# A change to a kernel

A Trainium2 kernel in Tile for eight cores. Each change is traced through the code before it is run; then its result is given, and at the end why.

## The inputs

From the reference program:

~~~python
D_MODEL = 1024
BATCH = 1
SEQ = 512
DEPTH = 2
N_MIXERS = 2
N_RWKV_LAYERS = (DEPTH + 1) // 2
N_ATTN_LAYERS = DEPTH // 2
RWKV_HEAD_SIZE = 64
RWKV_HEADS = D_MODEL // RWKV_HEAD_SIZE
RWKV_DECAY_LORA = max(32, int(round(1.8 * D_MODEL ** 0.5 / 32)) * 32)
RWKV_AAA_LORA = max(32, int(round(1.8 * D_MODEL ** 0.5 / 32)) * 32)
RWKV_MV_LORA = max(32, int(round(1.3 * D_MODEL ** 0.5 / 32)) * 32)
RWKV_GATE_LORA = max(32, int(round(0.6 * D_MODEL ** 0.8 / 32)) * 32)
RWKV_LN_EPS = 64e-5
ATTN_HEAD_DIM = 64
ATTN_HEADS = D_MODEL // ATTN_HEAD_DIM
DILATION_PAIRS = ((128, 1), (512, 4), (2048, 16))
N_GROUPS = len(DILATION_PAIRS)
BAND_BLOCK = max(w // d for w, d in DILATION_PAIRS)
NUM_BUCKETS = 32
MAX_DISTANCE = max(w for w, _ in DILATION_PAIRS)
NEG_INF = -1e30
D_FF = -(-8 * D_MODEL // (3 * 256)) * 256
RMS_EPS = 1e-6
kernel_name = "hybrid_rwkv7_dilated_attn_trunk"
~~~

The reference program's inputs, by name, type and shape, before any split over the cores:

~~~text
x: bfloat16 [1, 512, 1024]
mix_norm: bfloat16 [2, 1024]
ffn_norm: bfloat16 [2, 1024]
ffn_w_in: bfloat16 [2, 1024, 5632]
ffn_w_out: bfloat16 [2, 2816, 1024]
rwkv_mu: bfloat16 [1, 6, 1024]
rwkv_w_rkv: bfloat16 [1, 3, 1024, 1024]
rwkv_w0: bfloat16 [1, 1024]
rwkv_w1: bfloat16 [1, 1024, 64]
rwkv_w2: bfloat16 [1, 64, 1024]
rwkv_a0: bfloat16 [1, 1024]
rwkv_a1: bfloat16 [1, 1024, 64]
rwkv_a2: bfloat16 [1, 64, 1024]
rwkv_v0: bfloat16 [0, 1024]
rwkv_v1: bfloat16 [0, 1024, 32]
rwkv_v2: bfloat16 [0, 32, 1024]
rwkv_g1: bfloat16 [1, 1024, 160]
rwkv_g2: bfloat16 [1, 160, 1024]
rwkv_k_k: bfloat16 [1, 1024]
rwkv_k_a: bfloat16 [1, 1024]
rwkv_r_k: bfloat16 [1, 1024]
rwkv_ln_w: bfloat16 [1, 1024]
rwkv_ln_b: bfloat16 [1, 1024]
rwkv_w_o: bfloat16 [1, 1024, 1024]
attn_w_qkv: bfloat16 [1, 1024, 9216]
attn_q_gain: bfloat16 [1, 3, 64]
attn_k_gain: bfloat16 [1, 3, 64]
attn_w_o: bfloat16 [1, 1024, 1024]
rel_bias: bfloat16 [32, 48]
~~~

## The kernel

This version passes the check below. Parts that the changes do not touch are left out, as marked.

~~~python
import math
import ml_dtypes
import numpy as np
import concourse.bass as bass
from concourse import mybir
from concourse.kernels.custom_comms import mesh
A8 = ("core_a", "core_b", "hbm")
RG = [list(range(8))]
BF = mybir.dt.bfloat16
F32 = mybir.dt.float32
HF = mybir.dt.float16
AF = mybir.ActivationFunctionType
OP = mybir.AluOpType
AX = mybir.AxisListType
NEG = -1e30
T = 512
AGP, AGR, A2A = "R p f -> S p R f", "R p f -> S (R p) f", "R p S f -> S p R f"
DUMP = None
def input_shard_spec():
    return {
        "ffn_w_out": (None, A8, None),
        "rwkv_w_rkv": (None, None, None, A8),
# ... lines 23 to 25 left out
        "rwkv_a2": (None, None, A8),
        "rwkv_g2": (None, None, A8),
        "rwkv_k_k": (None, A8),
        "rwkv_k_a": (None, A8),
        "rwkv_r_k": (None, A8),
        "rwkv_ln_w": (None, A8),
        "rwkv_ln_b": (None, A8),
        "rwkv_w_o": (None, None, A8),
        "attn_w_o": (None, None, A8),
    }
def _bucket(dist):
    dist = np.asarray(dist)
    f = np.log(np.maximum(dist, 1).astype(np.float32) / np.float32(16)) / np.float32(math.log(128.0)) * np.float32(16)
    large = np.minimum(16 + f.astype(np.int32), 31)
    return np.where(dist < 16, dist, large)
# ... lines 41 to 71 left out
def kernel(tc, ins, outs):
    nc = tc.nc
    V, S, G, PE = nc.vector, nc.scalar, nc.gpsimd, nc.tensor
    out = outs[0]
    pid = nc.sync.partition_id()
    vpid = V.partition_id()
    cm_np, oh_np, fm_np = _constants()
# ... lines 79 to 82 left out
    with (
        tc.sbuf_pool(name="sb", bufs=1) as sb,
        tc.psum_pool(name="pp", bufs=8) as pp,
        tc.tile_pool(name="dr", bufs=1, space=bass.MemoryType.DRAM) as dr,
        tc.manual_schedule(engines={mybir.EngineType.Activation, mybir.EngineType.PE, mybir.EngineType.DVE, mybir.EngineType.Pool}),
    ):
        cur = [sb]
        def tl(name, shape, dt=BF, tag=None, bufs=None, pool=None):
            return (pool or cur[0]).tile(shape, dt, name=name, tag=tag or name, bufs=bufs)
        phase = tc.sbuf_pool(name="pa", bufs=1)
        pa = phase.__enter__()
        def ps(name, shape=(128, 512), dt=F32):
            return pp.tile(list(shape), dt, name=name, tag="ps")
        def ld(t, src, eng=None):
            (eng or nc.sync).dma_start(out=t, in_=src)
        def dump(name, ap):
            if DUMP == name:
                n, w = ap.shape[0], ap.shape[1]
                d = tl("dump", [n, w])
                V.tensor_copy(out=d[:], in_=ap)
                nc.sync.dma_start(out=out[0, 0:n, 0:w], in_=d[:])
        def dump2(name, a, b):
            if DUMP == name:
                d = tl("dump", [128, 512])
                V.tensor_copy(out=d[:, 0:256], in_=a)
                V.tensor_copy(out=d[:, 256:512], in_=b)
                nc.sync.dma_start(out=out[0, 0:128, 0:512], in_=d[:])
        HS = [slice(0, 256), slice(256, 512)]
        def table(name):
            S.preload_act_table_set(name)
        LNEXP, TANH, SILU = "natural_log_exp_and_others", "exp_and_others", "silu_and_others"
# ... lines 114 to 116 left out
        idh = tl("idh", [128, 128], HF)
        x = ins["x"][0]
        xt = []
        for i in range(4):
            if i == 2:
                mu = tl("mu", [128, 6, 8], pool=pa)
                ld(mu[:], ins["rwkv_mu"][0].rearrange("a (p k) -> p a k", k=8))
                g0 = tl("g0", [128, 8])
                ld(g0[:], ins["mix_norm"][0].rearrange("(p k) -> p k", k=8))
            t = tl(f"xt{i}", [128, 1024], pool=pa)
            ld(t[:], x[128 * i:128 * i + 128, :])
            xt.append(t)
            if i == 0:
                ld(idh[:], id_d[:, :])
        cm = tl("cm", [128, 6 * 128 + 256])
        ident, rev, bones, center, o64, r1024 = [cm[:, 128 * i:128 * i + 128] for i in range(6)]
        su, iu, sl, i64 = [cm[:, 768 + 64 * i:832 + 64 * i] for i in range(4)]
        w1, a1, g1 = [tl(n, [128, 8, w], pool=pa) for n, w in (("w1", 64), ("a1", 64), ("g1", 160))]
        wr = tl("wr", [128, 3, 8, 128], pool=pa)
        def load_wr(i):
            ld(wr[:, i], ins["rwkv_w_rkv"][0, i].rearrange("(p k) n -> p k n", k=8))
        load_wr(1)
        for t, n in ((w1, "rwkv_w1"), (a1, "rwkv_a1"), (g1, "rwkv_g1")):
            ld(t[:], ins[n][0].rearrange("(p k) n -> p k n", k=8))
        load_wr(0)
        load_wr(2)
        def load_in(l):
            w = tl(f"wi{l}", [128, 2, 8, 352], pool=sb if l == 0 else None)
            for j in range(2):
                ld(w[:, j], ins["ffn_w_in"][l, :, bass.ds(pid * 352 + 2816 * j, 352)].rearrange("(k p) n -> p k n", p=128))
            return w
        def load_out(l):
            wo = tl(f"wfo{l}", [128, 3, 1024], pool=sb if l == 0 else None)
            for m in range(3):
                n = min(128, 352 - 128 * m)
                ld(wo[0:n, m], ins["ffn_w_out"][l, 128 * m:128 * m + n, :])
            return wo
        names = ("rwkv_w0", "rwkv_a0", "rwkv_k_k", "rwkv_k_a", "rwkv_r_k", "rwkv_ln_w", "rwkv_ln_b")
        vb = tl("vb", [128, 7])
        vf = tl("vecf", [128, 7], F32)
        vec = {n[5:]: vf[:, i:i + 1] for i, n in enumerate(names)}
        for i, n in enumerate(names):
            ld(vb[:, i:i + 1], ins[n][0].rearrange("(p o) -> p o", o=1))
        w2 = tl("w2", [64, 128], pool=pa)
        ld(w2[:], ins["rwkv_w2"][0])
        a2 = tl("a2", [64, 128], pool=pa)
        ld(a2[:], ins["rwkv_a2"][0])
        ld(cm[:], cm_d[:, :])
        gainf = tl("gainf", [128, 3, 8], F32)
        todo = []
        def chore(n):
            for _ in range(n):
                if todo:
                    w, gi, k = todo.pop(0)
                    V.tensor_scalar(out=w[:, :, k], in0=w[:, :, k], scalar1=gainf[:, gi, k:k + 1], scalar2=None, op0=OP.mult)
        def fold(w, gi, eng, ks=range(8)):
            for k in ks:
                eng.tensor_scalar(out=w[:, :, k], in0=w[:, :, k], scalar1=gainf[:, gi, k:k + 1], scalar2=None, op0=OP.mult)
        def const(name, val, dt=F32, shape=(128, 1)):
            t = tl(name, list(shape), dt)
            G.memset(t[:], val)
            return t
        eps6 = const("eps6", 1e-6)
        epsln = const("epsln", 64e-5)
        epskk = const("epskk", 9 * math.log(2.0))
        eps12 = const("eps12", 1e-12)
        one1 = const("one1", 1.0, BF)
        epsr = const("epsr", 1e-6 / 1024, BF, (8, 128))
        rm2 = const("rm2", 1.0, BF, (128, 512))
        G.memset(rm2[:].rearrange("p (c t) -> p c t", t=64)[:, :, 0:1], 0.0)
        cur[0] = pa
        def warm(n):
            scratch = ps("scratch")
            for _ in range(n):
                PE.matmul(scratch[:], rmask[:, 0:128], rmask[:], start=True, stop=True)
        def fill(n):
            scratch = ps("scratch", (128, 256))
            for _ in range(n):
                PE.matmul(scratch[:], rmask[:, 0:128], rmask[:, 0:256], start=True, stop=True)
        gm = tl("gm", [128, 6, 8], F32)
        G.tensor_tensor(out=gm[:], in0=mu[:], in1=g0[:].unsqueeze(1).to_broadcast([128, 6, 8]), op=OP.mult)
        gn = tl("gn", [128, 6, 8], F32)
        G.tensor_tensor(out=gn[:], in0=g0[:].unsqueeze(1).to_broadcast([128, 6, 8]), in1=gm[:], op=OP.subtract)
        g0b = tl("g0b", [128, 8, 64], HF)
        G.tensor_copy(out=g0b[:], in_=g0[:].unsqueeze(2).to_broadcast([128, 8, 64]))
        mub = [tl(f"mub{i}", [128, 8, 64], HF) for i in range(3)]
        for i in range(3):
            G.tensor_tensor(out=mub[i][:], in0=g0b[:], in1=mu[:, 3 + i].unsqueeze(2).to_broadcast([128, 8, 64]), op=OP.mult)
        warm(7)
        ssq = tl("ssq", [128, 4, 2], F32)
        ssqb = [tl(f"ssqb{i}", [128, 1], F32) for i in range(4)]
        rs0 = tl("rs0", [128, 4], F32)
        hT = tl("hT", [128, 8, 513], HF)
        G.memset(hT[:, :, 0:1], 0.0)
        junk = [tl(f"junk{i}", [128, 1024], BF) for i in range(2)]
        def sumsq(i):
            S.activation(out=junk[0][:, 0:512], in_=xt[i][:, 0:512], func=AF.Square, scale=1.0 / 32, accum_out=ssq[:, i, 0:1])
            V.scalar_tensor_tensor(out=junk[1][:, 0:512], in0=xt[i][:, 512:1024], scalar=1.0 / 1024, in1=xt[i][:, 512:1024], op0=OP.mult, op1=OP.mult, accum_out=ssqb[i][:])
            V.tensor_scalar(out=ssqb[i][:], in0=ssqb[i][:], scalar1=1e-6, scalar2=None, op0=OP.add)
        def scales(i):
            S.activation(out=rs0[:, i:i + 1], in_=ssq[:, i, 0:1], func=AF.Ln, bias=ssqb[i][:])
            S.activation(out=rs0[:, i:i + 1], in_=rs0[:, i:i + 1], func=AF.Exp, scale=-0.5)
        dgs, trps = [None] * 4, {}
        def diag(i):
            dgs[i] = tl(f"dg{i}", [128, 128], HF)
            V.tensor_scalar(out=dgs[i][:], in0=idh[:], scalar1=rs0[:, i:i + 1], scalar2=None, op0=OP.mult)
        def flip(i):
            for j in range(2):
                p = trps[i, j] = ps("trp", (128, 4, 128))
                for k in range(4):
                    PE.matmul(p[:, k], xt[i][:, 4 * j + k::8], dgs[i][:], start=True, stop=True)
        def land(i, j):
            o = hT[:, 4 * j:4 * j + 4, 1 + 128 * i:129 + 128 * i]
            if j == 0:
                S.activation(out=o, in_=trps[i, j][:], func=AF.Copy)
            else:
                V.tensor_copy(out=o, in_=trps[i, j][:])
        sumsq(0)
        scales(0)
        sumsq(1)
        diag(0)
        flip(0)
        scales(1)
        sumsq(2)
        diag(1)
        flip(1)
        land(0, 0)
        scales(2)
        land(0, 1)
        diag(2)
        flip(2)
        sumsq(3)
        land(1, 0)
        scales(3)
        land(1, 1)
        diag(3)
        flip(3)
        for i in (2, 3):
            land(i, 0)
            land(i, 1)
        wrs = [tl("wrm", [128, 3, 8, 128], HF), tl("wrn", [128, 3, 8, 128], HF)]
        def scale_k(i, eng, j, k):
            t, gg = wrs[1 - j], (gn, gm)[j]
            eng.tensor_scalar(out=t[:, i, k], in0=wr[:, i, k], scalar1=gg[:, i, k:k + 1], scalar2=None, op0=OP.mult)
        def scale_w(i, eng, which=(0, 1)):
            for j in which:
                t, gg = wrs[1 - j], (gn, gm)[j]
                for k in range(8):
                    if eng is S:
                        S.activation(out=t[:, i, k], in_=wr[:, i, k], func=AF.Copy, scale=gg[:, i, k:k + 1])
                    else:
                        eng.tensor_scalar(out=t[:, i, k], in0=wr[:, i, k], scalar1=gg[:, i, k:k + 1], scalar2=None, op0=OP.mult)
        scale_w(1, S, (0,))
        scale_w(1, G, (1,))
        table(TANH)
        ho = tl("ho", [128, 8, 65], HF)
        V.tensor_copy(out=ho[:], in_=hT[:, :, bass.ds(vpid * 64, 65)])
        xx = tl("xx", [128, 8, 64], HF)
        V.tensor_tensor(out=xx[:], in0=ho[:, :, 0:64], in1=ho[:, :, 1:65], op=OP.subtract)
        hog = tl("hog", [128, 8, 64], HF)
        V.tensor_tensor(out=hog[:], in0=ho[:, :, 1:65], in1=g0b[:], op=OP.mult)
        xm = []
        for i in range(3):
            t = tl(f"xm{i}", [128, 8, 64], HF)
            V.tensor_tensor(out=t[:], in0=xx[:], in1=mub[i][:], op=OP.mult)
            V.tensor_tensor(out=t[:], in0=t[:], in1=hog[:], op=OP.add)
            xm.append(t)
        def mix_part(p, i, ks, hooks={}):
            for k in ks:
                PE.matmul(p[:], wrs[k < 8][:, i, k % 8], hT[:, k % 8, (k < 8):512 + (k < 8)], start=(k == 0), stop=(k == 15))
                if k + 1 in hooks:
                    hooks[k + 1]()
        pl = [ps("pl", (128, 2, 64)) for _ in range(2)]
        def lora(parts):
            for o, n, t, w, c in ((0, 64, xm[0], w1, 0), (1, 64, xm[1], a1, 0), (2, 128, xm[2], g1, 0), (3, 32, xm[2], g1, 128))[parts]:
                for k in range(8):
                    PE.matmul(pl[o // 2][0:n, o % 2], w[:, k, c:c + n], t[:, k], start=(k == 0), stop=(k == 7))
        pk_ = ps("prkv")
        mix_part(pk_, 1, range(16), {8: lambda: lora(slice(0, 2))})
        V.tensor_copy(out=vf[:], in_=vb[:])
        hv = tl("hv", [128, 4], F32)
        V.tensor_scalar(out=hv[:, 0:1], in0=vec["w0"], scalar1=0.5, scalar2=None, op0=OP.mult)
        V.tensor_scalar(out=hv[:, 1:2], in0=vec["a0"], scalar1=0.5, scalar2=None, op0=OP.mult)
        V.tensor_scalar(out=hv[:, 2:3], in0=vec["k_a"], scalar1=0.5, scalar2=None, op0=OP.mult)
        V.tensor_scalar(out=hv[:, 3:4], in0=vec["k_a"], scalar1=-0.5, scalar2=1.0, op0=OP.mult, op1=OP.add)
        for k in range(8):
            scale_k(0, V, 0, k)
        hwa_s = tl("hwa_s", [64, 2, 64], HF)
        S.activation(out=hwa_s[:, 0], in_=pl[0][0:64, 0], func=AF.Tanh)
        S.activation(out=hwa_s[:, 1], in_=pl[0][0:64, 1], func=AF.Copy)
        sg = tl("sg", [128, 2, 64], F32)
        G.memset(sg[:], 0.0)
        hg_s = tl("hg_s", [128, 2, 64], HF)
        for k in range(6):
            scale_k(0, V, 1, k)
        hwa = tl("hwa", [64, 8, 2, 64], HF)
        hgx = tl("hgx", [128, 8, 2, 64], HF)
        hw, ha, hga, hgb = hwa[:, :, 0], hwa[:, :, 1], hgx[:, :, 0], hgx[0:32, :, 1]
        pat = "R p a f -> S p R a f"
        bh = tc.collective(replica_groups=RG, shared_outs=[hwa[:], hgx[:]], sems=2)
        cc = bh.__enter__()
        cc.wait_inc(cc.sems[0], cc.remote_dma_broadcast_einops(hwa[:], hwa_s[:], remote_sem=cc.sems[0], repeat=pat), acquire=[hwa[:]])
        ex = tl("ex", [128, 8, 66], BF)
        G.memset(ex[:, :, 0:2], 1.0)
        def copy_s(name, p):
            t = tl(name, [128, 512], HF)
            S.activation(out=t[:], in_=p[:], func=AF.Copy)
            return t
        k_ = copy_s("kf", pk_)
        kks = tl("kks", [128, 512], HF)
        V.tensor_scalar(out=kks[:], in0=k_[:], scalar1=vec["k_k"], scalar2=None, op0=OP.mult)
        sq = tl("sq", [128, 512], BF)
        V.tensor_tensor(out=sq[:], in0=kks[:], in1=kks[:], op=OP.mult)
        hk = {}
        def rates():
            pw = ps("pw")
            PE.matmul(pw[:].rearrange("p (r t) -> p r t", t=64), w2[:], hw, start=True, stop=True)
            pa_ = ps("pa")
            PE.matmul(pa_[:].rearrange("p (r t) -> p r t", t=64), a2[:], ha, start=True, stop=True)
            lora(slice(2, 4))
            tw = tl("tw", [128, 512], F32, tag="xt0")
            S.activation(out=tw[:], in_=pw[:], func=AF.Tanh, scale=0.5, bias=hv[:, 0:1])
            ta = tl("ta", [128, 512], HF)
            S.activation(out=sg[:, 0], in_=pl[1][:, 0], func=AF.Tanh, scale=0.5)
            S.activation(out=sg[0:32, 1], in_=pl[1][0:32, 1], func=AF.Tanh, scale=0.5)
            S.activation(out=ta[:], in_=pa_[:], func=AF.Tanh, scale=0.5, bias=hv[:, 1:2])
            hk["tw"], hk["ta"] = tw, ta
        def lengths():
            pk = ps("pk")
            PE.matmul(pk[:], bones, sq[:], start=True, stop=True)
            hk["pk"] = pk
        rates()
        tw, ta = hk["tw"], hk["ta"]
        table(LNEXP)
        c0 = 0.5 * math.exp(-0.5)
        ldc = tl("ldc", [128, 512], F32, tag="xt1")
        V.tensor_scalar(out=ldc[:], in0=tw[:], scalar1=-c0, scalar2=-c0, op0=OP.mult, op1=OP.add)
        V.tensor_scalar(out=hg_s[:], in0=sg[:], scalar1=0.5, scalar2=0.5, op0=OP.mult, op1=OP.add)
        cc.wait_inc(cc.sems[1], cc.remote_dma_broadcast_einops(hgx[:], hg_s[:], remote_sem=cc.sems[1], repeat=pat), acquire=[hgx[:]])
        bh.__exit__(None, None, None)
        scale_w(2, G)
        token = tl("token", [1, 8], HF)
        first = nc.sync.dma_start(out=token[:], in_=hgx[0:1, 0, 0, 0:8])
        cur[0] = sb
        with tc.issue_after(first.ins if hasattr(first, "ins") else first):
            gains = tl("gains", [128, 3, 8], pool=sb)
            for i, gsrc in enumerate((ins["ffn_norm"][0], ins["mix_norm"][1], ins["ffn_norm"][1])):
                ld(gains[:, i], gsrc.rearrange("(k p) -> p k", p=128))
            wi0 = load_in(0)
            g2a = tl("g2a", [128, 128], pool=pa)
            ld(g2a[:], ins["rwkv_g2"][0, 0:128])
            g2b = tl("g2b", [32, 128], pool=pa)
            ld(g2b[:], ins["rwkv_g2"][0, 128:160])
            xs = tl("xs", [128, 4, 128], pool=pa)
            ld(xs[:], x[:, bass.ds(pid * 128, 128)].rearrange("(i p) d -> p i d", p=128))
            wo0 = tl("wo0", [128, 8, 128], pool=sb)
            ld(wo0[:], ins["rwkv_w_o"][0].rearrange("(k p) n -> p k n", p=128))
            wq = tl("wq", [128, 9, 8, 128])
            for j in range(9):
                ld(wq[:, j], ins["attn_w_qkv"][0, :, bass.ds(pid * 128 + 1024 * j, 128)].rearrange("(k p) n -> p k n", p=128))
        cur[0] = pa
        for k in range(6, 8):
            scale_k(0, V, 1, k)
        pr_ = ps("prkv")
        mix_part(pr_, 0, range(16), {2: lengths})
        cum = tl("cum", [128, 512], F32, tag="xt2")
        V.tensor_tensor_scan(out=cum[:], data0=rm2[:], data1=ldc[:], initial=0.0, op0=OP.mult, op1=OP.add)
        rn = tl("rn", [128, 512], F32)
        V.tensor_scalar(out=rn[:], in0=hk["pk"][:], scalar1=1e-24, scalar2=None, op0=OP.max)
        rnb = tl("rnb", [128, 512], F32)
        S.activation(out=rnb[:], in_=rn[:], func=AF.Ln, scale=float(2 ** 18))
        S.activation(out=rnb[:], in_=rnb[:], func=AF.Exp, scale=-0.5, bias=epskk[:])
        def c3(t):
            return t[:].rearrange("p (c t) -> p c t", t=64)
        S.activation(out=ex[:, :, 2:66], in_=c3(cum), func=AF.Exp)
        e0, e1 = ex[:, :, 1:65], ex[:, :, 2:66]
        e2 = tl("e2", [128, 512], BF)
        S.activation(out=e2[:], in_=cum[:], func=AF.Exp, scale=-1.0)
        lamc = tl("lamc", [128, 8], F32)
        S.activation(out=lamc[:], in_=c3(cum)[:, :, 63], func=AF.Exp)
        r_ = copy_s("rf", pr_)
        pv0 = ps("prkv")
        vat = [0]
        def vstep(n):
            for k in range(vat[0], min(16, vat[0] + n)):
                PE.matmul(pv0[:], wrs[k < 8][:, 2, k % 8], hT[:, k % 8, (k < 8):512 + (k < 8)], start=(k == 0), stop=(k == 15))
            vat[0] += n
        vstep(2)
        kkn = tl("kkn", [128, 512], HF)
        V.tensor_tensor(out=kkn[:], in0=kks[:], in1=rnb[:], op=OP.mult)
        at = tl("at", [128, 512], BF)
        V.tensor_tensor(out=c3(at), in0=c3(kkn), in1=e0, op=OP.mult)
        av = tl("av", [128, 512], HF)
        V.tensor_scalar(out=av[:], in0=ta[:], scalar1=-0.5, scalar2=-0.5, op0=OP.mult, op1=OP.add)
        bv = tl("bv", [128, 512], HF)
        V.tensor_tensor(out=bv[:], in0=kkn[:], in1=av[:], op=OP.mult)
        bt = tl("bt", [128, 512], BF)
        V.tensor_tensor(out=bt[:], in0=bv[:], in1=e2[:], op=OP.mult)
        rk = tl("rk", [128, 512], HF)
        kco = tl("kco", [128, 512], HF)
        k2 = tl("k2", [128, 512], HF)
        kt = tl("kt", [128, 512], BF)
        rt = tl("rt", [128, 512], BF)
        def make_kt():
            V.tensor_scalar(out=kco[:], in0=ta[:], scalar1=hv[:, 2:3], scalar2=hv[:, 3:4], op0=OP.mult, op1=OP.add)
            V.tensor_tensor(out=k2[:], in0=k_[:], in1=kco[:], op=OP.mult)
            V.tensor_tensor(out=kt[:], in0=k2[:], in1=e2[:], op=OP.mult)
            G.tensor_scalar(out=rk[:], in0=k2[:], scalar1=vec["r_k"], scalar2=None, op0=OP.mult)
            G.tensor_tensor(out=rk[:], in0=rk[:], in1=r_[:], op=OP.mult)
            fold(wi0, 0, G, (2,))
        def make_rt():
            V.tensor_tensor(out=c3(rt), in0=c3(r_), in1=e1, op=OP.mult)
        G.tensor_copy(out=gainf[:], in_=gains[:])
        fold(wi0, 0, G, range(2))
        def hc(hf):
            for c in range(4 * hf, 4 * hf + 4):
                for h in range(2):
                    yield slice(64 * h, 64 * h + 64), slice(64 * c, 64 * c + 64), slice(64 * c - 256 * hf, 64 * c + 64 - 256 * hf)
        def quad(p, lhs, rhs, hf, ll=False, rl=False):
            for a, b, l in hc(hf):
                PE.matmul(p[a, l], lhs[a, l if ll else b], rhs[a, l if rl else b], start=True, stop=True)
        def v3(ap):
            return ap.rearrange("p (c t) -> p c t", t=64)
        def bc(mask, n=8):
            return mask.unsqueeze(1).to_broadcast([128, n, 64])
        def masked(name, hf, pairs, mask, dt=HF):
            p = ps("p" + name)
            for j, (lhs, rhs) in enumerate(pairs):
                quad(p[:, 256 * j:256 * j + 256], lhs, rhs, hf)
            n = 256 * len(pairs)
            t = tl(f"{name}{hf}", [128, n], BF)
            V.tensor_tensor(out=v3(t[:]), in0=v3(p[:, 0:n]), in1=bc(mask, n // 64), op=OP.mult)
            return t
        def tok(name, src, dt=BF):
            p = ps("p" + name)
            for hf in range(2):
                for a, b, l in hc(hf):
                    PE.matmul(p[a, b], src[a, b], ident[a, a], start=True, stop=True)
            t = tl(name, [128, 512], dt)
            S.activation(out=t[:], in_=p[:], func=AF.Copy)
            return t
        H2 = range(2)
        toks = {}
        toks["att"] = tok("att", at)
        vstep(3)
        toks["btt"] = tok("btt", bt)
        cp, cq, tT, akT = [0, 0], [0, 0], [0, 0], [0, 0]
        for hf in H2:
            cp[hf] = masked("pN", hf, ((at, bt),), sl)[:]
            cq[hf] = masked("qT", hf, ((bt, at),), su)[:]
        vstep(4)
        for hf in H2:
            t = tl(f"tT{hf}", [128, 256], HF)
            V.tensor_tensor(out=v3(t[:]), in0=v3(cq[hf]), in1=bc(i64, 4), op=OP.add)
            tT[hf] = t[:]
        rbk = [None, None]
        held = {}
        def power(lev, hf):
            n = 512 if lev < 4 else 256
            pp2 = ps("pp2")
            quad(pp2[:, 0:256], cq[hf], cp[hf], hf, True, True)
            if lev < 4:
                quad(pp2[:, 256:512], cp[hf], cq[hf], hf, True, True)
            t = tl(f"npq{hf}", [128, 512], HF, bufs=2)
            S.activation(out=t[:, 0:n], in_=pp2[:, 0:n], func=AF.Copy)
            cp[hf], cq[hf] = t[:, 0:256], t[:, 256:512]
        def absorb(hf):
            pt = ps("pt", (128, 256))
            quad(pt[:], cp[hf], tT[hf], hf, True, True)
            nt = tl(f"nt{hf}", [128, 256], HF, bufs=2)
            V.tensor_tensor(out=nt[:], in0=pt[:], in1=tT[hf], op=OP.add)
            tT[hf] = nt[:]
        for lev in range(5):
            for hf in H2:
                if lev > 0:
                    absorb(hf)
                power(lev, hf)
            if lev == 0:
                vstep(2)
                make_kt()
            if lev == 1:
                vstep(2)
                make_rt()
            if lev == 2:
                vstep(3)
                v_ = copy_s("vf", pv0)
                for f in H2:
                    akT[f] = masked("akT", f, ((kt, at),), su)[:]
            if lev == 3:
                toks["vt"] = tok("vt", v_, HF)
                rbk[0] = masked("rbk", 0, ((bt, rt), (kt, rt)), iu)
        zs = tl("zs", [128, 512], HF)
        pz = ps("pz")
        for hf in H2:
            quad(pz[:, HS[hf]], akT[hf], toks["vt"], hf, True, False)
        S.activation(out=zs[:], in_=pz[:], func=AF.Copy)
        absorb(0)
        att, vt, btt = [toks[n] for n in ("att", "vt", "btt")]
        ktt = tl("ktt", [128, 512])
        W, U0, MT, GT, pNn, py = [[None, None] for _ in range(6)]
        def part_w(hf, hook=None):
            pW = ps("pW", (128, 256))
            quad(pW[:], tT[hf], att, hf, True, False)
            W[hf] = tl(f"W{hf}", [128, 256], BF)
            S.activation(out=W[hf][:], in_=pW[:], func=AF.Copy)
            pU = ps("pU", (128, 256))
            quad(pU[:], tT[hf], zs, hf, True, False)
            if hook:
                hook()
            U0[hf] = tl(f"U0{hf}", [128, 256], HF)
            V.tensor_copy(out=U0[hf][:], in_=pU[:])
        def make_ktt():
            p = ps("pktt")
            for hf in H2:
                for a, b, l in hc(hf):
                    PE.matmul(p[a, b], kt[a, b], ident[a, a], start=True, stop=True)
            S.activation(out=ktt[:], in_=p[:], func=AF.Copy)
        def part_m(hf, hook=None):
            pM = ps("pM", (128, 256))
            quad(pM[:], W[hf], btt, hf, True, False)
            if hook:
                hook()
            MT[hf] = tl(f"MT{hf}", [128, 256], BF)
            V.tensor_tensor(out=v3(MT[hf][:]), in0=v3(pM[:]), in1=bc(i64, 4), op=OP.add)
            pNn[hf] = ps("pNn", (128, 256))
            for i, (a, b, l) in enumerate(hc(hf)):
                PE.matmul(pNn[hf][a, l], btt[a, b], U0[hf][a, l], start=(i < 2), stop=False, skip_group_check=True)
                PE.matmul(pNn[hf][a, l], ktt[a, b], vt[a, b], start=False, stop=True, skip_group_check=True)
        def part_g(hf, hook=None):
            pG = ps("pG", (128, 256))
            quad(pG[:], W[hf], rbk[hf], hf, True, True)
            if hook:
                hook()
            GT[hf] = tl(f"GT{hf}", [128, 256], HF)
            V.tensor_tensor(out=GT[hf][:], in0=pG[:], in1=rt[:, HS[hf]], op=OP.add)
            py[hf] = ps("py", (128, 256))
            for i, (a, b, l) in enumerate(hc(hf)):
                l2 = slice(l.start + 256, l.stop + 256)
                PE.matmul(py[hf][a, l], U0[hf][a, l], rbk[hf][a, l], start=(i < 2), stop=False, skip_group_check=True)
                PE.matmul(py[hf][a, l], vt[a, b], rbk[hf][a, l2], start=False, stop=True, skip_group_check=True)
        def bank(c):
            return c // 4, slice(64 * (c % 4), 64 * (c % 4) + 64)
        st = {}
        def advance(c):
            f, l = bank(c)
            if c > 0:
                for h in range(2):
                    a = slice(64 * h, 64 * h + 64)
                    PE.matmul(pNn[f][a, l], MT[f][a, l], st[c][a], start=False, stop=True, skip_group_check=True)
            s = tl(f"st{c}", [128, 64], HF)
            V.tensor_scalar(out=s[:], in0=pNn[f][:, l], scalar1=lamc[:, c:c + 1], scalar2=None, op0=OP.mult)
            st[c + 1] = s
        def readout(c):
            f, l = bank(c)
            for h in range(2):
                a = slice(64 * h, 64 * h + 64)
                PE.matmul(py[f][a, l], st[c][a], GT[f][a, l], start=False, stop=True, skip_group_check=True)
        gnt = {}
        def norm_a(hf):
            yb = tl("yb", [128, 256], HF, bufs=2)
            if hf == 0:
                S.activation(out=yb[:], in_=py[hf][:], func=AF.Copy)
            else:
                V.tensor_copy(out=yb[:], in_=py[hf][:])
            gnt[hf] = yb
        def norm_b(hf):
            pc = ps("pc", (128, 256))
            PE.matmul(pc[:], center, gnt[hf][:], start=True, stop=True)
            ysq = tl("ysq", [128, 256], BF, bufs=2)
            S.activation(out=ysq[:], in_=pc[:], func=AF.Square)
            gnt[hf] = (pc, ysq)
        def bonus():
            G.tensor_tensor(out=bg[:], in0=pbs[:], in1=v_[:], op=OP.mult)
            G.tensor_tensor(out=bg[:], in0=bg[:], in1=gate[:], op=OP.mult)
            G.tensor_tensor(out=bg[:], in0=bg[:], in1=gb[:], op=OP.add)
        def norm_c(hf):
            pc, ysq = gnt[hf]
            pv = ps("pv", (128, 256))
            PE.matmul(pv[:], o64, ysq[:], start=True, stop=True)
            yc = tl("yc", [128, 256], F32, bufs=2)
            V.tensor_tensor(out=yc[:], in0=pc[:], in1=gw[:, HS[hf]], op=OP.mult)
            rl = tl("rl", [128, 256], F32, bufs=2)
            S.activation(out=rl[:], in_=pv[:], func=AF.Ln, bias=epsln[:])
            S.activation(out=rl[:], in_=rl[:], func=AF.Exp, scale=-0.5)
            gnt[hf] = (yc, rl)
        def norm_d(hf):
            pc, rl = gnt[hf]
            yn = tl("yn", [128, 256], F32, bufs=2)
            V.tensor_tensor(out=yn[:], in0=pc[:], in1=rl[:], op=OP.mult)
            yo = tl(f"yo{hf}", [128, 256], HF)
            V.tensor_tensor(out=yo[:], in0=yn[:], in1=bg[:, HS[hf]], op=OP.add)
            return yo
        def block(outs, n):
            return tc.collective(replica_groups=RG, shared_outs=outs, sems=n)
        def send(cc, i, *pairs):
            inc = 0
            for dst, src, pat in pairs:
                kw = {"rearrange": pat} if pat == A2A else {"repeat": pat}
                inc += cc.remote_dma_broadcast_einops(dst, src, remote_sem=cc.sems[i], **kw)
            return cc, i, inc, [d for d, _, _ in pairs]
        def recv(sent):
            cc, i, inc, outs = sent
            cc.wait_inc(cc.sems[i], inc, acquire=outs)
        def big(name):
            return tl(name, [128, 8, 256], HF, pool=sb)
        last = {}
        def mix_out(name, hf, ga, w, res):
            p = ps("pgp", (128, 256))
            for k in range(8):
                PE.matmul(p[:], w[:, k], ga[:, k], start=(k == 0), stop=(k == 7))
            t = tl(f"xr{name}{hf}", [128, 256], HF, pool=sb)
            V.tensor_tensor(out=t[:], in0=p[:], in1=res, op=OP.add)
            return t
        def square(xr):
            s2 = tl("s2", [128, 256], BF, bufs=2, pool=sb)
            S.activation(out=s2[:], in_=xr[:], func=AF.Square)
            return s2
        def sumrow(s2):
            p = ps("pss", (1, 256))
            PE.matmul(p[:], one1[:], s2[:], start=True, stop=True)
            row = tl("row", [1, 256], BF, bufs=2, pool=sb)
            V.tensor_copy(out=row[:], in_=p[:])
            return row
        def rstd(hf, sp):
            pr = ps("prs", (128, 256))
            PE.matmul(pr[:], r1024[0:8], sp[:], start=True, stop=True)
            rs = tl(f"rs{hf}", [128, 256], F32)
            S.activation(out=rs[:], in_=pr[:], func=AF.Ln, bias=eps6[:])
            S.activation(out=rs[:], in_=rs[:], func=AF.Exp, scale=-0.5)
            return rs
        def gu_mm(m, hg, w, hook=None):
            n = min(128, 352 - 128 * m)
            p = ps("pf", (128, 2, 256))
            for j in range(2):
                for k in range(8):
                    PE.matmul(p[0:n, j], w[:, j, k, 128 * m:128 * m + n], hg[:, k], start=(k == 0), stop=(k == 7))
                if j == 0 and hook:
                    hook()
            return p
        def gu_ev(m, p, rs):
            n = min(128, 352 - 128 * m)
            gu = tl("gu", [128, 2, 256], HF, bufs=3)
            V.tensor_tensor(out=gu[0:n], in0=p[0:n], in1=rs[0:n].unsqueeze(1).to_broadcast([n, 2, 256]), op=OP.mult)
            return gu
        def act(hf, m, gu):
            n = min(128, 352 - 128 * m)
            s_ = tl("silu", [128, 256], HF, bufs=3)
            S.activation(out=s_[0:n], in_=gu[0:n, 0], func=AF.Silu)
            a = tl(f"act{hf}{m}", [128, 256], HF)
            last["act"] = V.tensor_tensor(out=a[0:n], in0=s_[0:n], in1=gu[0:n, 1], op=OP.mult)
            return a, n
        def gate_up(hf, m, hg, rs, w):
            return act(hf, m, gu_ev(m, gu_mm(m, hg, w), rs))
        def evac(i, o, p):
            if i % 2 == 0:
                S.activation(out=o, in_=p, func=AF.Copy)
            else:
                V.tensor_copy(out=o, in_=p)
        def ffn_out(hf, acts, wo, hook=None):
            snd = big(f"ga{hf}")
            for e in range(4):
                p = ps("pfo", (128, 2, 256))
                for d in range(2):
                    c = 128 * (2 * e + d)
                    for m, (a, n) in enumerate(acts):
                        PE.matmul(p[:, d], wo[0:n, m, c:c + 128], a[0:n], start=(m == 0), stop=(m == 2))
                evac(e, snd[:, 2 * e:2 * e + 2], p[:])
                if e == 1 and hook:
                    hook()
            return snd
        def ffn_sum(name, hf, rcv, res):
            p = ps("pfs", (128, 256))
            for k in range(8):
                PE.matmul(p[:], ident, rcv[:, k], start=(k == 0), stop=(k == 7))
            t = tl(f"xf{name}{hf}", [128, 256], HF)
            V.tensor_tensor(out=t[:], in0=p[:], in1=res[:], op=OP.add)
            return t
        yo, ga = [0, 0], [big(f"ga{hf}") for hf in H2]
        hg, sp = [big(f"hg{hf}") for hf in H2], [tl(f"sp{hf}", [8, 256], pool=sb) for hf in H2]
        bw = block([t[:] for t in ga + hg + sp], 6)
        cc = bw.__enter__()
# ... lines 698 to 701 left out
        pg = ps("pg")
        PE.matmul(pg[:].rearrange("p (r t) -> p r t", t=64), g2a[:], hga, start=True, stop=False)
        PE.matmul(pg[:].rearrange("p (r t) -> p r t", t=64), g2b[:], hgb, start=False, stop=True)
        part_w(0, lambda: absorb(1))
        make_ktt()
# ... lines 707 to 716 left out
        bonus()
        fold(wi0, 0, G, range(3, 7))
        advance(1)
        part_m(1, lambda: advance(2))
        prb = ps("prbk")
        rbk[1] = tl("rbk1", [128, 512], BF)
        def rbk1(j, lhs):
            c = slice(256 * j, 256 * j + 256)
            quad(prb[:, c], lhs, rt, 1)
            V.tensor_tensor(out=v3(rbk[1][:, c]), in0=v3(prb[:, c]), in1=bc(iu, 4), op=OP.mult)
# ... lines 727 to 748 left out
        yo[1] = norm_d(1)
        fold(wi0, 0, V, (7,))
        px = ps("px", (128, 512))
        for i in range(4):
            PE.matmul(px[:, 128 * i:128 * i + 128], xs[:, i], ident, start=True, stop=True)
        x0 = tl("x0", [128, 512], HF, pool=sb)
        S.activation(out=x0[:], in_=px[:], func=AF.Copy)
        g1_ = send(cc, 1, (ga[1][:], yo[1][:], AGP))
# ... lines 757 to 760 left out
        def rowsum(cc, i, hf, sp):
            late[hf] = send(cc, i, (sp[hf][:], sumrow(s2[hf])[:], AGR))
        x1[0] = mix_out("a", 0, ga[0], wo0, x0[:, HS[0]])
        h0_ = send(cc, 2, (hg[0][:], x1[0][:], AGP))
        s2[0] = square(x1[0])
        fill(6)
        rowsum(cc, 3, 0, sp)
        recv(g1_)
        x1[1] = mix_out("a", 1, ga[1], wo0, x0[:, HS[1]])
        h1_ = send(cc, 4, (hg[1][:], x1[1][:], AGP))
        s2[1] = square(x1[1])
        fill(2)
        recv(h0_)
        g00 = gu_mm(0, hg[0], wi0, lambda: rowsum(cc, 5, 1, sp))
        recv(late[0])
        recv(h1_)
# ... lines 777 to 779 left out
        phase = tc.sbuf_pool(name="pb", bufs=1)
        cur[0] = phase.__enter__()
        token1 = tl("token1", [1, 8])
        go = nc.sync.dma_start(out=token1[:], in_=sp[1][0:1, 0:8])
        with tc.issue_after(go.ins if hasattr(go, "ins") else go):
            ffw0 = wi0, load_out(0)
            oh = tl("oh", [33, 3, 512])
            ld(oh[:], oh_d[:, :, :])
            fm = tl("fm", [128, 516], F32)
            ld(fm[:], fm_d[:, :])
            tb = tl("tb", [33, 3, 2])
            G.memset(tb[32:33], 1.0)
            ld(tb[0:32], ins["rel_bias"].rearrange("b (g x) -> b g x", g=3)[:, :, bass.ds(pid * 2, 2)])
            qkg = tl("qkg", [128, 6])
            for h in range(2):
                ld(qkg[64 * h:64 * h + 64, 0:3], ins["attn_q_gain"][0].rearrange("g e -> e g"))
                ld(qkg[64 * h:64 * h + 64, 3:6], ins["attn_k_gain"][0].rearrange("g e -> e g"))
            qkgf = tl("qkgf", [128, 6], F32)
        G.tensor_scalar(out=qkgf[:, 0:3], in0=qkg[:, 0:3], scalar1=0.125, scalar2=None, op0=OP.mult)
        G.tensor_copy(out=qkgf[:, 3:6], in_=qkg[:, 3:6])
        todo += [(wq, 1, k) for k in range(8)]
        def second(rs, sp):
            rs[1] = rstd(1, sp[1])
            table(SILU)
# ... lines 804 to 818 left out
        tvd = dr.tile([2, 3, 512], BF, name="tvd")
        tvs = tl("tvs", [66, 512], pool=sb)
        p = ps("tvp", (66, 512))
        for g in range(3):
            PE.matmul(p[32 * g:32 * g + 2], tb[:, g], oh[:, g], start=True, stop=True)
        for g in range(3):
            S.activation(out=tvs[32 * g:32 * g + 2], in_=p[32 * g:32 * g + 2], func=AF.Copy)
            ld(tvd[:, g], tvs[32 * g:32 * g + 2])
        biasr = tl("biasr", [128, 2, 512], pool=sb)
        bias = tl("bias", [128, 2, 512], pool=sb)
        for h in range(2):
            for g, (o, n) in enumerate(((0, 256), (256, 128), (384, 128))):
                v = tvd[h:h + 1, g, :]
                ld(biasr[:, h, o:o + n], bass.AP(v.tensor, v.offset, [[1, 128], [1, n]]))
        acts[1].append(gate_up(1, 1, hg[1], rs[1], ffw0[0]))
        chore(2)
# ... lines 835 to 844 left out
        def finish_a():
            x2[1] = ffn_sum("a", 1, rcv[1], x1[1])
            late["h"] = send(cc, 4, (hg2[1][:], x2[1][:], AGP))
            s2[1] = square(x2[1])
        wo1 = tl("wo1", [128, 8, 128])
        def finish_b():
            rowsum(cc, 5, 1, sp2)
            recv(late["h"])
            recv(late[1])
            bf.__exit__(None, None, None)
            token2 = tl("token2", [1, 8])
            go = nc.sync.dma_start(out=token2[:], in_=sp2[1][0:1, 0:8])
            with tc.issue_after(go.ins if hasattr(go, "ins") else go):
                late["ffw1"] = load_in(1), load_out(1)
                ld(wo1[:], ins["attn_w_o"][0].rearrange("(k p) n -> p k n", p=128))
        qk = [[tl(f"qk{g}{c}", [128, 512], HF) for c in range(2)] for g in range(3)]
        vv = [tl(f"vg{g}", [128, 4, 128], HF) for g in range(3)]
# ... lines 862 to 866 left out
        def qk_a(hf, g):
            p = ps("pqk", (128, 2, 256))
            for c in range(2):
                for k in range(8):
                    PE.matmul(p[:, c], wq[:, 3 * g + c, k], hg2[hf][:, k], start=(k == 0), stop=(k == 7))
            s1 = tl("s1", [128, 2, 256], BF, bufs=2)
            S.activation(out=s1[:], in_=p[:], func=AF.Square)
            held[hf, g] = (p, s1)
        def qk_b(hf, g):
            p, s1 = held[hf, g]
            p2 = ps("pqs", (128, 2, 256))
            for c in range(2):
                PE.matmul(p2[:, c], o64, s1[:, c], start=True, stop=False)
                PE.matmul(p2[:, c], epsr[:], sp2[hf][:], start=False, stop=True)
            l1 = tl("l1", [128, 2, 256], F32, bufs=2)
            S.activation(out=l1[:], in_=p2[:], func=AF.Ln, bias=eps12[:])
            S.activation(out=l1[:], in_=l1[:], func=AF.Exp, scale=-0.5)
            for c in range(2):
                V.scalar_tensor_tensor(out=qk[g][c][:, HS[hf]], in0=p[:, c], scalar=qkgf[:, 3 * c + g:3 * c + g + 1], in1=l1[:, c], op0=OP.mult, op1=OP.mult)
        def rcols(hf):
            prc = ps("prc", (128, 2))
            for b in range(2):
                PE.matmul(prc[:, b:b + 1], sp2[hf][:, 128 * b:128 * b + 128], r1024[0:8, 0:1], start=True, stop=True)
            o = rcol[:, 0, 2 * hf:2 * hf + 2]
            S.activation(out=o, in_=prc[:], func=AF.Ln, bias=eps6[:])
            S.activation(out=o, in_=o, func=AF.Exp, scale=-0.5)
        def class_rcols():
            prc = ps("prc", (128, 4))
            for hf in H2:
                for r in range(4):
                    PE.matmul(prc[64 * hf:64 * hf + 64, r:r + 1], sp2[hf][:, r::4], r1024[0:8, 0:1], start=True, stop=True)
            o = rcol[:, 1]
            S.activation(out=o, in_=prc[:], func=AF.Ln, bias=eps6[:])
            S.activation(out=o, in_=o, func=AF.Exp, scale=-0.5)
        def proj_v0(hf):
            p = ps("pvv", (128, 2, 128))
            for b in range(2):
                for k in range(8):
                    PE.matmul(p[:, b], hg2[hf][:, k, 128 * b:128 * b + 128], wq[:, 2, k], start=(k == 0), stop=(k == 7))
            V.tensor_tensor(out=vv[0][:, 2 * hf:2 * hf + 2], in0=p[:], in1=rcol[:, 0, 2 * hf:2 * hf + 2].unsqueeze(2).to_broadcast([128, 2, 128]), op=OP.mult)
        def proj_vc(g, part):
            if part == 0:
                held["v"] = ps("pvv", (128, 4, 128))
            p = held["v", g] = held["v"]
            for r in (2 * part, 2 * part + 1):
                for k in range(8):
                    for hf in H2:
                        PE.matmul(p[64 * hf:64 * hf + 64, r], hg2[hf][:, k, r::4], wq[:, 3 * g + 2, k], start=(k == 0), stop=(k == 7))
        def scale_vc(g):
            p = held["v", g]
            V.tensor_tensor(out=vv[g][:], in0=p[:], in1=rcol[:, 1].unsqueeze(2).to_broadcast([128, 4, 128]), op=OP.mult)
        def flip_bias():
            for h in range(2):
                p = ps("pbi")
                PE.matmul(p[:], rev, biasr[:, h], start=True, stop=True)
                V.tensor_copy(out=bias[:, h], in_=p[:])
        def logits(s, h, e):
            a = slice(64 * h, 64 * h + 64)
            p = ps("plg")
            x_ = tl("plgb", [128, 512], F32, bufs=3)
            lo = 128 if (s == 0 and e == 0) else 0
            for j in range(2):
                b = 2 * e + j
                o = 256 * j
                z = lo if j == 0 else 0
                if s == 0:
                    PE.matmul(p[:, o + z:o + 256], qk[0][0][a, 128 * b:128 * b + 128], qk[0][1][a, 128 * b - 128 + z:128 * b + 128], start=True, stop=True)
                else:
                    for g in range(2):
                        PE.matmul(p[:, o + 128 * g:o + 128 * g + 128], qk[1 + g][0][a, b::4], qk[1 + g][1][a, b::4], start=True, stop=True)
            for j in range(2):
                z = lo if j == 0 else 0
                o = 256 * j
                V.tensor_tensor_reduce(
                    out=x_[:, o + z:o + 256], in0=p[:, o + z:o + 256], in1=bias[:, h, 256 * s + z:256 * s + 256],
                    scale=-1.0, scalar=-NEG, op0=OP.add, op1=OP.min, accum_out=stat[:, 2 * s, 0, h, 2 * e + j:2 * e + j + 1],
                )
            return x_, lo
        def expo(s, h, e, p, lo):
            x_ = tl("pexp", [128, 512], HF, bufs=3)
            for j in range(2):
                z = 256 * j + (lo if j == 0 else 0)
                S.activation(out=x_[:, z:256 * j + 256], in_=p[:, z:256 * j + 256], func=AF.Exp, scale=-1.0, bias=stat[:, 2 * s, 0, h, 2 * e + j:2 * e + j + 1], accum_out=stat[:, 2 * s, 1, h, 2 * e + j:2 * e + j + 1])
            return x_, lo
        def turn(s, h, e, x_, lo):
            pt_ = ps("ptr", (128, 512), HF)
            for j in range(lo // 128, 4):
                PE.transpose(pt_[:, 128 * j:128 * j + 128], x_[:, 128 * j:128 * j + 128], idh[:])
            return pt_, lo
        def keep(i, s, h, e, pt_, lo):
            V.tensor_copy(out=pT[:, s, h, e, lo:512], in_=pt_[:, lo:512])
        U = [(0, 0, 0), (0, 1, 0), (0, 0, 1), (0, 1, 1), (1, 0, 0), (1, 1, 0), (1, 0, 1), (1, 1, 1)]
        L = {}
        def lg(*ii):
            for i in ii:
                L[i] = logits(*U[i])
        def ex(*ii):
            for i in ii:
                L[i] = expo(*U[i], *L[i])
        def tr(*ii):
            for i in ii:
                L[i] = turn(*U[i], *L[i])
        def kp(*ii):
            for i in ii:
                keep(i, *U[i], *L[i])
# ... lines 972 to 983 left out
        def pv_near():
            for h in range(2):
                hh = slice(64 * h, 64 * h + 64)
                for b in range(4):
                    o = po[b // 2][hh, 0, 128 * (b % 2):128 * (b % 2) + 128]
                    q = pT[:, 0, h, b // 2, 256 * (b % 2):256 * (b % 2) + 256]
                    if b > 0:
                        PE.matmul(o, vv[0][:, b - 1, hh], q[:, 0:128], start=True, stop=False)
                    PE.matmul(o, vv[0][:, b, hh], q[:, 128:256], start=(b == 0), stop=True)
        def pv_far(e):
            for h in range(2):
                hh = slice(64 * h, 64 * h + 64)
                for r in (2 * e, 2 * e + 1):
                    q = pT[:, 1, h, e, 256 * (r % 2):256 * (r % 2) + 256]
                    for hf in H2:
                        o = po[hf][hh, 1, r::4]
                        PE.matmul(o, vv[1][:, r, hh], q[:, 64 * hf:64 * hf + 64], start=True, stop=False)
                        PE.matmul(o, vv[2][:, r, hh], q[:, 128 + 64 * hf:192 + 64 * hf], start=False, stop=True)
# ... lines 1002 to 1064 left out
        V.tensor_copy(out=stat[:, 1].rearrange("p a b c -> p (a b) c"), in_=prm[0][:])
        pv_far(0)
        pv_far(1)
        M = tl("M", [128, 2, 4], F32)
        V.tensor_tensor(out=M[:], in0=stat[:, 0, 0], in1=stat[:, 1, 0], op=OP.min)
        ww = tl("ww", [128, 2, 2, 4], F32)
        V.tensor_tensor(out=ww[:].rearrange("p a b c -> p a (b c)"), in0=M[:].rearrange("p b c -> p (b c)").unsqueeze(1).to_broadcast([128, 2, 8]), in1=stat[:, 0:2, 0].rearrange("p a b c -> p a (b c)"), op=OP.subtract)
# ... lines 1072 to 1076 left out
        V.tensor_tensor(out=zz[:], in0=ww[:], in1=stat[:, 0:2, 1], op=OP.mult)
        zt = tl("zt", [128, 2, 4], F32)
        V.tensor_tensor(out=zt[:], in0=zz[:, 0], in1=zz[:, 1], op=OP.add)
        V.reciprocal(out=zt[:], in_=zt[:])
        wv = tl("wv", [128, 2, 2, 4], HF)
        V.tensor_tensor(out=wv[:].rearrange("p a b c -> p a (b c)"), in0=ww[:].rearrange("p a b c -> p a (b c)"), in1=zt[:].rearrange("p b c -> p (b c)").unsqueeze(1).to_broadcast([128, 2, 8]), op=OP.mult)
        x3, rs3, acts = [[0, 0] for _ in range(3)]
        ga = [big(f"ga{hf}") for hf in H2]
        hgt = tl("hgt", [128, 2, 8, 256], HF)
        hg3, sp3 = [hgt[:, 0], hgt[:, 1]], [tl(f"sp{hf}", [8, 256], pool=sb) for hf in H2]
        ba = block([t[:] for t in ga] + hg3 + [t[:] for t in sp3], 6)
        cc = ba.__enter__()
        gs = []
        oT = [0, 0]
        for hf in H2:
# ... lines 1092 to 1098 left out
            oT[hf] = tl(f"oT{hf}", [128, 256], HF)
            V.tensor_tensor(out=oT[hf][:], in0=oo[:, 0], in1=oo[:, 1], op=OP.add)
            gs.append(send(cc, hf, (ga[hf][:], oT[hf][:], AGP)))
        dump2("oT", oT[0][:], oT[1][:])
# ... lines 1103 to 1118 left out
        xsel = tl("xsel", [128, 4, 128], HF)
        ld(xsel[:].unsqueeze(1), hgt[:, bass.ds(pid // 4, 1), bass.ds((pid % 2) * 4, 4), bass.ds(((pid // 2) % 2) * 128, 128)])
        rs3[0] = rstd(0, sp3[0])
        g00 = gu_ev(0, g00, rs3[0])
# ... lines 1123 to 1125 left out
        CH = tuple((128 * j, 128) for j in range(4))
        fina, finb = [tl(f"fin{j}", [128, 8, 256], BF) for j in range(2)]
        fin = [t[:, :, o:o + 128] for t in (fina, finb) for o in (0, 128)]
        rcv = [tl(f"rc{j}", [128, 8, n], HF) for j, (_, n) in enumerate(CH)]
        be = block([t[:] for t in rcv] + fin, 8)
        cc = be.__enter__()
        wo = ffw1[1]
        snds = [tl(f"snd{j}", [128, 8, w], HF) for j, (_, w) in enumerate(CH)]
        def piece(j, ii=range(4)):
            c, w = CH[j]
            snd = snds[j]
            for i in ii:
                p = ps("pfo", (128, 2, w))
                for m in range(3):
                    a, n = acts[i // 2][m]
                    PE.matmul(p[:], a[0:n, 128 * (i % 2):128 * (i % 2) + 128], wo[0:n, m].rearrange("p (f c) -> p f c", f=2)[:, :, c:c + w], start=(m == 0), stop=(m == 2))
                evac(i, snd[:, 2 * i:2 * i + 2], p[:])
            if ii[-1] == 3:
                return send(cc, j, (rcv[j][:], snd[:], A2A))
        def total(j):
            recv(es[j])
            c, w = CH[j]
            p = ps("pfs", (128, w))
            for k in range(w // 128):
                PE.matmul(p[:, 128 * k:128 * k + 128], xsel[:, c // 128 + k], ident, start=(k == 0), stop=False, skip_group_check=True)
            for k in range(8):
                PE.matmul(p[:], ident, rcv[j][:, k], start=False, stop=(k == 7), skip_group_check=True)
            xo = tl(f"xo{j}", [128, w], BF)
            V.tensor_copy(out=xo[:], in_=p[:])
            return send(cc, 4 + j, (fin[j], xo[:], AGP))
# ... lines 1156 to 1164 left out
        oo_ = out[0].rearrange("(i p) (f j n) -> j f p i n", p=128, f=2, j=2)
        for j, t in enumerate((fina, finb)):
            for b in range(2):
                ld(oo_[j, b], t[:, b::2], (nc.sync, nc.scalar)[b])
        phase.__exit__(None, None, None)
~~~

## The check

Each version is built for the chip and then run in the instruction-level simulator with its race detector on. The run must end, and the outputs must be finite and agree with the reference within bounds. A version can fail by a data race, a semaphore race, a deadlock, NaN or inf, wrong values, a read of memory that it has not written, or a refusal by the build. The simulator fills memory that was never written with NaN and refuses most reads of bytes that still belong to an earlier tile. Tile gives a tile its slot at its first write; tiles of one tag take their slots in the order in which the code first writes them, while other ready work may be reordered; a deadlock over slots is found when the kernel is built.

## Change 1, to the kernel above

~~~diff
--- before.py
+++ after.py
@@ -307,7 +307,7 @@
         sg = tl("sg", [128, 2, 64], F32)
         G.memset(sg[:], 0.0)
         hg_s = tl("hg_s", [128, 2, 64], HF)
-        for k in range(6):
+        for k in range(8):
             scale_k(0, V, 1, k)
         hwa = tl("hwa", [64, 8, 2, 64], HF)
         hgx = tl("hgx", [128, 8, 2, 64], HF)
@@ -318,6 +318,27 @@
         cc.wait_inc(cc.sems[0], cc.remote_dma_broadcast_einops(hwa[:], hwa_s[:], remote_sem=cc.sems[0], repeat=pat), acquire=[hwa[:]])
         ex = tl("ex", [128, 8, 66], BF)
         G.memset(ex[:, :, 0:2], 1.0)
+        scale_w(2, G)
+        token = tl("token", [1, 8], HF)
+        first = nc.sync.dma_start(out=token[:], in_=hwa[0:1, 0, 0, 0:8])
+        cur[0] = sb
+        with tc.issue_after(first.ins if hasattr(first, "ins") else first):
+            gains = tl("gains", [128, 3, 8], pool=sb)
+            for i, gsrc in enumerate((ins["ffn_norm"][0], ins["mix_norm"][1], ins["ffn_norm"][1])):
+                ld(gains[:, i], gsrc.rearrange("(k p) -> p k", p=128))
+            wi0 = load_in(0)
+            g2a = tl("g2a", [128, 128], pool=pa)
+            ld(g2a[:], ins["rwkv_g2"][0, 0:128])
+            g2b = tl("g2b", [32, 128], pool=pa)
+            ld(g2b[:], ins["rwkv_g2"][0, 128:160])
+            xs = tl("xs", [128, 4, 128], pool=pa)
+            ld(xs[:], x[:, bass.ds(pid * 128, 128)].rearrange("(i p) d -> p i d", p=128))
+            wo0 = tl("wo0", [128, 8, 128], pool=sb)
+            ld(wo0[:], ins["rwkv_w_o"][0].rearrange("(k p) n -> p k n", p=128))
+            wq = tl("wq", [128, 9, 8, 128])
+            for j in range(9):
+                ld(wq[:, j], ins["attn_w_qkv"][0, :, bass.ds(pid * 128 + 1024 * j, 128)].rearrange("(k p) n -> p k n", p=128))
+        cur[0] = pa
         def copy_s(name, p):
             t = tl(name, [128, 512], HF)
             S.activation(out=t[:], in_=p[:], func=AF.Copy)
@@ -354,35 +375,12 @@
         V.tensor_scalar(out=hg_s[:], in0=sg[:], scalar1=0.5, scalar2=0.5, op0=OP.mult, op1=OP.add)
         cc.wait_inc(cc.sems[1], cc.remote_dma_broadcast_einops(hgx[:], hg_s[:], remote_sem=cc.sems[1], repeat=pat), acquire=[hgx[:]])
         bh.__exit__(None, None, None)
-        scale_w(2, G)
-        token = tl("token", [1, 8], HF)
-        first = nc.sync.dma_start(out=token[:], in_=hgx[0:1, 0, 0, 0:8])
-        cur[0] = sb
-        with tc.issue_after(first.ins if hasattr(first, "ins") else first):
-            gains = tl("gains", [128, 3, 8], pool=sb)
-            for i, gsrc in enumerate((ins["ffn_norm"][0], ins["mix_norm"][1], ins["ffn_norm"][1])):
-                ld(gains[:, i], gsrc.rearrange("(k p) -> p k", p=128))
-            wi0 = load_in(0)
-            g2a = tl("g2a", [128, 128], pool=pa)
-            ld(g2a[:], ins["rwkv_g2"][0, 0:128])
-            g2b = tl("g2b", [32, 128], pool=pa)
-            ld(g2b[:], ins["rwkv_g2"][0, 128:160])
-            xs = tl("xs", [128, 4, 128], pool=pa)
-            ld(xs[:], x[:, bass.ds(pid * 128, 128)].rearrange("(i p) d -> p i d", p=128))
-            wo0 = tl("wo0", [128, 8, 128], pool=sb)
-            ld(wo0[:], ins["rwkv_w_o"][0].rearrange("(k p) n -> p k n", p=128))
-            wq = tl("wq", [128, 9, 8, 128])
-            for j in range(9):
-                ld(wq[:, j], ins["attn_w_qkv"][0, :, bass.ds(pid * 128 + 1024 * j, 128)].rearrange("(k p) n -> p k n", p=128))
-        cur[0] = pa
-        for k in range(6, 8):
-            scale_k(0, V, 1, k)
         pr_ = ps("prkv")
         mix_part(pr_, 0, range(16), {2: lengths})
         cum = tl("cum", [128, 512], F32, tag="xt2")
-        V.tensor_tensor_scan(out=cum[:], data0=rm2[:], data1=ldc[:], initial=0.0, op0=OP.mult, op1=OP.add)
         rn = tl("rn", [128, 512], F32)
         V.tensor_scalar(out=rn[:], in0=hk["pk"][:], scalar1=1e-24, scalar2=None, op0=OP.max)
+        V.tensor_tensor_scan(out=cum[:], data0=rm2[:], data1=ldc[:], initial=0.0, op0=OP.mult, op1=OP.add)
         rnb = tl("rnb", [128, 512], F32)
         S.activation(out=rnb[:], in_=rn[:], func=AF.Ln, scale=float(2 ** 18))
         S.activation(out=rnb[:], in_=rnb[:], func=AF.Exp, scale=-0.5, bias=epskk[:])
~~~

### Trace

1. Hunks in order:
 - Hunk 1: `for k in range(6)` becomes `range(8)` for `scale_k(0, V, 1, k)`. This touches `wrs[0][:, 0, 6:8]`, `wr[:, 0]`, `gm`.
 - Hunk 2: `scale_w(2, G)`, `token`, and the `issue_after` loads (`gains`, `wi0`, `g2a`, `g2b`, `xs`, `wo0`, `wq`) now stand after the `cc.sems[0]` wait, inside block `bh`. The token reads `hwa[0:1, 0, 0, 0:8]`, no longer `hgx`.
 - Hunk 3: the old copies go, including the later `scale_k` for k 6 and 7, and the scan into `cum` moves below the write of `rn`.

2. `scale_k` with j=1 gives `wrs[1 - j]` = `wrs[0]` and `gg` = `gm`. Trip k=0 writes `wrs[0][:, 0, 0]`, k=5 slice 5, and k=6 and k=7 the slices once written after `bh`. The j=0 loop already fills `wrs[1][:, 0, 0..7]`. The consumer `mix_part(pr_, 0, range(16), ...)` uses `wrs[k < 8]`: k=0 takes `wrs[1][:, 0, 0]`, k=8 `wrs[0][:, 0, 0]`, k=14 and k=15 slices 6 and 7. All sixteen slices are written, each once. `gm` is written much earlier on Pool and `wr[:, 0]` by `load_wr(0)`; Tile tracks both dependencies.

3. `scale_w(2, G)` makes 16 Pool instructions: j=0 reads `gn` into `wrs[1][:, 2, k]`, j=1 reads `gm` into `wrs[0][:, 2, k]`. All operands are SBUF, so Pool is legal. Its new Pool neighbour before is `G.memset(ex[:, :, 0:2], 1.0)`, disjoint. Could Pool cores read another core's stale partitions? The Trainium skill's GPSIMD page says core k serves partitions 16k to 16k+15; each operand here keeps its partition, so core-to-core reads do not arise. Readers of `wrs[.][:, 2]` are in `vstep`, later.

4. Who writes the token's bytes? `cc.wait_inc(cc.sems[0], cc.remote_dma_broadcast_einops(hwa[:], hwa_s[:], ...), acquire=[hwa[:]])` precedes the token. `hwa` is [64, 8, 2, 64] HF, so `hwa[0:1, 0, 0, 0:8]` is 8 elements, matching `token` [1, 8] HF. Both halves of the sender are filled: `hwa_s[:, 0]` by Tanh and `hwa_s[:, 1]` by Copy. The acquire covers the whole tile and orders the read, just as it orders the PE reads of `hw` and `ha` in `rates()` within the same block. A read beside those reads cannot conflict, and no later write to `hwa` is printed.

5. Can waiting on `hwa` close a cycle? The token on SP waits for all eight slots. Each core's first send depends on `hwa_s`, hence `pl[0]`, `xm`, `w1` and `a1`, none of which depends on `token` or the loads behind it. The second send needs `hg_s`, from `sg`, from `lora(slice(2, 4))`, using `xm[2]` and `g1`; none is loaded in the gated block. If the second send queues behind `scale_w(2, G)` or behind the loads, it is late, but those need only the first exchange. `issue_after` adds edges only to instructions traced inside its own block, and no collective call is traced there.

6. Do the loads overwrite anything now that they start before `hgx` lands? `gains`, `wi0`, `wo0` are in `sb`, `wq` follows `cur[0] = sb`, and `g2a`, `g2b`, `xs` are in `pa`; each has its own tag. The pools and shapes are unchanged, so no space grows. `cur[0] = pa` is restored before `copy_s`, so `kf`, `kks` and `sq` stay in `pa`.

7. What goes with the removed `hgx` token? SP's wait for the second exchange. The remaining `hgx` readers are the two matmuls into `pg`, covered by `acquire=[hgx[:]]` on `sems[1]`, which is unchanged. Each of the two semaphores still has one send and one wait. `g2a` and `g2b` are loaded before `pg`, and `gains` before `G.tensor_copy(out=gainf[:], in_=gains[:])`.

8. Scan order: DVE now runs `rn`, then the scan. `rn` reads `hk["pk"]`, set by the hook at k+1=2 inside `mix_part`; `lengths` needs `sq`, not `cum`. `ldc` and `rm2` are ready. `cum` takes tag "xt2" from `xt[2]`, whose readers `sumsq(2)` and `flip(2)` are earlier and independent of `rn`. The Exp reads of `cum` still follow. No slot cycle appears.

9. The riskiest new access is the SP read of `hwa` inside the open block. The line that closes it is the `sems[0]` wait with `acquire=[hwa[:]]`. The builder's handling of block exit is not printed and leaves a small doubt. The forecast is a pass, with loads merely started earlier.

Verdict before the run: it passes the check (chance of passing: 88 in 100).

### Result

The version passed the check.

## Why change 1 passed

A near version read memory that it had not written, or went out of bounds:

~~~text
concourse.bass_interp.WorkerFailure: Worker process crashed during simulation: 1 (exit code 1), 2 (exit code 1), 3 (exit code 1), 4 (exit code 1), 5 (exit code 1), 6 (exit code 1), 7 (exit code 1), 8 (exit code 1)
Worker 1 raised RuntimeError: Attempt to read data for sbuf tensor wrm_275 (id: 50) accessed memory that's uninitialized
(The other workers' errors are in this exception's `raised`, and on stderr.)
~~~

From that version to this one:

~~~diff
--- before.py
+++ after.py
@@ -308,5 +308,5 @@
         G.memset(sg[:], 0.0)
         hg_s = tl("hg_s", [128, 2, 64], HF)
-        for k in range(6):
+        for k in range(8):
             scale_k(0, V, 1, k)
         hwa = tl("hwa", [64, 8, 2, 64], HF)
@@ -379,6 +379,4 @@
         mix_part(pr_, 0, range(16), {2: lengths})
         cum = tl("cum", [128, 512], F32, tag="xt2")
-        for k in range(6, 8):
-            scale_k(0, V, 1, k)
         rn = tl("rn", [128, 512], F32)
         V.tensor_scalar(out=rn[:], in0=hk["pk"][:], scalar1=1e-24, scalar2=None, op0=OP.max)
~~~

The place most easily broken is the order of writer and reader for `wrs[0]`, the tile named "wrm". `scale_k(0, V, 1, k)` writes `wrs[0][:, 0, k]`. `mix_part(pr_, 0, range(16), {2: lengths})` reads `wrs[k < 8][:, i, k % 8]`, so its trips k=8 to 15 read all eight slices, and the last two trips need slices 6 and 7.

In the near version the first loop was `range(6)`, and `for k in range(6, 8)` stood after `mix_part`. The message names a read of `wrm_275` that is uninitialized; the message gives no slice, but the two loops are the only lines that differ, so it is slices 6 and 7, which trips 14 and 15 read. Tile takes dependencies from the order of the code, so a write that comes after the read cannot feed it.

In this version `for k in range(8)` writes all eight slices before `mix_part`, and the later loop is gone. The kernel before the change was protected by its `range(6, 8)` loop standing ahead of `pr_`.

The moved token is safe too. It reads `hwa`, which `acquire=[hwa[:]]` covers: the wait executes nothing itself, but this core's later reads of that buffer wait for the count. That rule is settled from the tools' source; the write-before-read rule comes from the check and the message.

On a chip. No chip run of this version is shown, and a pass in the simulator leaves that open.

The trace in hindsight. The forecast was right. Step 2 decided it: it counted slices 0 to 7 of `wrs[0]` and matched k=14 and k=15 to slices 6 and 7, which are what the near version lacked. Step 9 ranked the `hwa` read as the riskiest access, while the near run points to step 2's slices. The pass settles, for the simulator, the doubt about the token inside the open block and about block exit. The reader lists in steps 3 and 7 cover the printed lines only.

To carry over. When a loop that prepares slices of a weight tile is split, merged or moved past a matmul loop, count the slices written in code order before the first matmul that reads each one.
